# A change to a kernel

A Trainium2 kernel in Tile. Each change is traced through the code before it is run; then its result is given, and at the end why.

## The inputs

From the reference program:

~~~python
D_MODEL = 1024
BATCH = 1
SEQ = 256
DEPTH = 2
N_MIXERS = 2
CONV_WIDTH = 3
N_HEADS = 8
HEAD_DIM = 64
V_DIM = 2 * HEAD_DIM
ROPE_THETA = 500000.0
ROT_DIM = HEAD_DIM // 4
Q_BLOCK = 128
D_FF = 2816
N_EXPERTS = 8
TOP_K = 2
D_FF_EXPERT = 3584
RMS_EPS = 1e-6
N_CONV_LAYERS = (DEPTH + 1) // 2
N_ATTN_LAYERS = DEPTH // 2
kernel_name = 'hybrid_shortconv_diffattn_moe_encoder'
_drawn_inputs = setup_inputs
def setup_inputs(seed: int = 0) -> dict:
    key = jax.random.key(seed)
    ks = iter(jax.random.split(key, 32))
    D = D_MODEL
    QKV = 2 * N_HEADS * HEAD_DIM * 2 + N_HEADS * V_DIM
    def nrm(shape, scale):
        return jax.random.normal(next(ks), shape, jnp.float32) * scale
    def gain(shape):
        return 1.0 + 0.05 * jax.random.normal(next(ks), shape, jnp.float32)
    return {
        'x': jax.random.normal(next(ks), (BATCH, SEQ, D), jnp.float32),
        'positions': jnp.broadcast_to(jnp.arange(SEQ, dtype=jnp.int32), (BATCH, SEQ)),
        'norm_mix': gain((DEPTH, D)),
        'norm_ffn': gain((DEPTH, D)),
        'conv_in': nrm((N_CONV_LAYERS, D, 3 * D), D ** -0.5),
        'conv_w': nrm((N_CONV_LAYERS, CONV_WIDTH, D), CONV_WIDTH ** -0.5),
        'conv_out': nrm((N_CONV_LAYERS, D, D), D ** -0.5),
        'attn_in': nrm((N_ATTN_LAYERS, D, QKV), D ** -0.5),
        'q_norm': gain((N_ATTN_LAYERS, HEAD_DIM)),
        'k_norm': gain((N_ATTN_LAYERS, HEAD_DIM)),
        'lam_q1': nrm((N_ATTN_LAYERS, HEAD_DIM), 0.1),
        'lam_k1': nrm((N_ATTN_LAYERS, HEAD_DIM), 0.1),
        'lam_q2': nrm((N_ATTN_LAYERS, HEAD_DIM), 0.1),
        'lam_k2': nrm((N_ATTN_LAYERS, HEAD_DIM), 0.1),
        'subln': gain((N_ATTN_LAYERS, V_DIM)),
        'attn_out': nrm((N_ATTN_LAYERS, N_HEADS * V_DIM, D), (N_HEADS * V_DIM) ** -0.5),
        'ffn_w1': nrm((N_CONV_LAYERS, D, D_FF), D ** -0.5),
        'ffn_w3': nrm((N_CONV_LAYERS, D, D_FF), D ** -0.5),
        'ffn_w2': nrm((N_CONV_LAYERS, D_FF, D), D_FF ** -0.5),
        'router': nrm((N_ATTN_LAYERS, D, N_EXPERTS), D ** -0.5),
        'moe_w1': nrm((N_ATTN_LAYERS, N_EXPERTS, D, D_FF_EXPERT), D ** -0.5),
        'moe_w3': nrm((N_ATTN_LAYERS, N_EXPERTS, D, D_FF_EXPERT), D ** -0.5),
        'moe_w2': nrm((N_ATTN_LAYERS, N_EXPERTS, D_FF_EXPERT, D), D_FF_EXPERT ** -0.5),
    }
def setup_inputs(seed=0):
    import zlib
    import numpy as np
    out = dict(_drawn_inputs(seed))
    spreads = {}
    factors = {'lam_q1': 3.224, 'lam_k1': 8.0, 'lam_q2': 2.744, 'lam_k2': 5.128}
    for name, (base, spread) in spreads.items():
        noise = np.random.default_rng([zlib.crc32(name.encode()), seed]).standard_normal(out[name].shape)
        drawn = base * np.exp(spread * noise) if base else spread * noise
        out[name] = jnp.asarray(drawn.astype(out[name].dtype))
    for name, factor in factors.items():
        out[name] = (out[name] * factor).astype(out[name].dtype)
    return out
~~~

## The kernel

This version passes the check below. Parts that the changes do not touch are left out, as marked.

~~~python
import math
from contextlib import ExitStack
import numpy as np
import concourse.bass as bass
import concourse.tile as tile
from concourse import mybir
from concourse.bass import ds
from concourse._compat import with_exitstack
F32 = mybir.dt.float32
F32R = mybir.dt.float32r
I32 = mybir.dt.int32
BF16 = mybir.dt.bfloat16
AF = mybir.ActivationFunctionType
OP = mybir.AluOpType
AX = mybir.AxisListType
ET = mybir.EngineType
PSUM = bass.MemoryType.PSUM
P = 128
D = 1024
KD = D // P
NT = 256
NB = NT // P
DFF = 2816
KF = DFF // P
NE = 8
DFE = 3584
KE = DFE // P
NH = 8
HD = 64
ROT = 16
THETA = 500000.0
EPS = 1e-6
LAMBDA_INIT = 0.8 - 0.6 * math.exp(-0.3 * 1)
UNIT = 2048
RAW = 8
SPL = 4
GB = 3
HB = 1
NARROW = 64
ORDER = (0, 7, 1, 6, 2, 5, 3, 4)
WIDE = 4
def _round12(v):
    m, e = math.frexp(v)
    return math.ldexp(round(m * 4096.0), e - 12)
def _turn_parts(n):
    from fractions import Fraction
    pi = Fraction(3141592653589793238462643383279502884197169399375105820974944592307816406286,
                  10 ** 75)
    c = 1 / (2 * pi)
    out = []
    for _ in range(n):
        v = _round12(float(c))
        out.append(v)
        c -= Fraction(v)
    return out
@with_exitstack
def kernel_body(ctx: ExitStack, tc: tile.TileContext, x_in, positions, norm_mix, norm_ffn, conv_in,
                       conv_w, conv_out, attn_in, q_norm, k_norm, lam_q1, lam_k1, lam_q2, lam_k2, subln,
                       attn_out, ffn_w1, ffn_w3, ffn_w2, router, moe_w1, moe_w3, moe_w2, out):
    nc = tc.nc
    V, S, T = nc.vector, nc.scalar, nc.tensor
    const = ctx.enter_context(tc.tile_pool(name="const", bufs=1))
    small = ctx.enter_context(tc.tile_pool(name="small", bufs=2))
    rawp = ctx.enter_context(tc.tile_pool(name="raw", bufs=RAW))
    splp = ctx.enter_context(tc.tile_pool(name="spl", bufs=SPL))
    work = ctx.enter_context(tc.tile_pool(name="work", bufs=2))
    psum = ctx.enter_context(tc.tile_pool(name="psum", bufs=4, space=PSUM))
    def mm_bank(name="mm"):
        return psum.tile([P, 512], F32, name=name, tag="mm", bufs=4)
    def yd_bank(name="yd"):
        return psum.tile([P, 512], F32, name=name, tag="yd", bufs=2)
    def tp_bank(name="tp"):
        return psum.tile([P, 512], F32, name=name, tag="tp", bufs=2)
    def tok(b):
        return slice(b * P, (b + 1) * P)
    def bcast(ap, off, n):
        return bass.AP(tensor=ap.tensor, offset=ap.offset + off, ap=[[0, P], [1, n]])
    def split(hi, lo, src):
        S.activation(hi, src, AF.Copy)
        V.tensor_tensor(lo, src, hi.bitcast(F32), op=OP.subtract)
    class Stream:
        def __init__(self, units, whole=0):
            self.units = units
            self.whole = whole
            self.raw = {}
            self.spl = {}
            self.nd = 0
            self.ns = 0
            self.done = 0
        def dma_to(self, j):
            while self.nd <= min(j, len(self.units) - 1):
                src, nk, nf = self.units[self.nd]
                src = src()
                r = rawp.tile([P, UNIT], F32, name="raw", tag="raw")
                rv = r[:, :nk * nf].rearrange("p (k f) -> p k f", k=nk)
                parts = 2 if self.nd == len(self.units) - 1 else 1
                for i in range(parts):
                    k = slice(i * nk // parts, (i + 1) * nk // parts)
                    nc.sync.dma_start(rv[:, k], src[:, k])
                self.raw[self.nd] = r
                self.nd += 1
        def split_to(self, j):
            while self.ns <= min(j, len(self.units) - 1):
                i = self.ns
                self.dma_to(i)
                _, nk, nf = self.units[i]
                n = nk * nf
                r = self.raw.pop(i)
                hi = splp.tile([P, UNIT], F32R, name="whi", tag="whi")
                lo = splp.tile([P, UNIT], F32R, name="wlo", tag="wlo")
                step = n if i >= self.whole else n // 2
                for c in range(0, n, step):
                    split(hi[:, c:c + step], lo[:, c:c + step], r[:, c:c + step])
                self.spl[i] = [t[:, :n].rearrange("p (k f) -> p k f", k=nk) for t in (hi, lo)]
                self.ns += 1
                self.dma_to(i + RAW)
        def get(self, i):
            self.split_to(i)
            return self.spl[i]
        def release(self, ahead=SPL):
            self.spl.pop(self.done)
            self.done += 1
            self.split_to(self.done - 1 + ahead)
    def cols(w, c0, cw, k0, nk):
        def src():
            a = w() if callable(w) else w
            return a[k0 * P:(k0 + nk) * P, c0:c0 + cw].rearrange("(k p) f -> p k f", p=P)
        return (src, nk, cw)
    def down_units(w, k0, k1):
        return [cols(w, 0, D, k, 2) for k in range(k0, k1, 2)]
    ci, co = conv_in[0], conv_out[0]
    f1, f3, f2 = ffn_w1[0], ffn_w3[0], ffn_w2[0]
    ai, ao = attn_in[0], attn_out[0]
    units = []
    for j in range(4):
        for part in (1, 2, 0):
            units.append(cols(ci, part * D + j * 256, 256, 0, KD))
    units += down_units(co, 0, KD)
    FCH = [(c0, min(512, DFF - c0)) for c0 in range(0, DFF, 512)]
    FPARTS = [(0, 3), (3, len(FCH))]
    for n0, n1 in FPARTS:
        for c0, cw in FCH[n0:n1]:
            nk = min(KD, UNIT // cw)
            for w in (f1, f3):
                for k0 in range(0, KD, nk):
                    units.append(cols(w, c0, cw, k0, nk))
        units += down_units(f2, 4 * n0, min(4 * n1, KF))
    for c0 in (0, 1024, 2048, 512, 1536, 2560):
        for k0 in (0, 4):
            units.append(cols(ai, c0, 512, k0, 4))
    units += down_units(ao, 0, KD)
    ECH = DFE // 512
    def expert_units(w1, w3, w2):
        us = []
        for n in range(ECH):
            for w in (w1, w3):
                for k0 in (0, 4):
                    us.append(cols(w, n * 512, 512, k0, 4))
            if n >= 1:
                us += down_units(w2, 4 * n - 4, 4 * n)
        return us + down_units(w2, KE - 4, KE)
    chosen = {}
    def expert_of(i):
        if i not in chosen:
            chosen[i] = nc.values_load(chosen["tile"][0:1, i:i + 1], engines=[ET.SP], min_val=0, max_val=NE - 1)
        return chosen[i]
    def weights_of(w, i):
        return lambda: w[0, ds(expert_of(i), 1)].rearrange("o k f -> (o k) f")
    n_static = len(units)
    units += expert_units(moe_w1[0, 0], moe_w3[0, 0], moe_w2[0, 0])
    for i in range(1, NE):
        units += expert_units(*(weights_of(w, i) for w in (moe_w1, moe_w3, moe_w2)))
    st = Stream(units, n_static)
    x = const.tile([P, NB, D], F32)
    xf = x_in.rearrange("o (b p) d -> (o b) p d", p=P)
    outf = out.rearrange("o (b p) d -> (o b) p d", p=P)
    gains = {}
    def load_gain(key, ap, row, eng=nc.gpsimd):
        g = work.tile([P, D], F32, name="gain", tag="gain", bufs=1)
        eng.dma_start(g, bcast(ap, row * D, D))
        gains[key] = g
    phases = ctx.enter_context(ExitStack())
    hp = phases.enter_context(tc.tile_pool(name="hp", bufs=1))
    ph1 = ctx.enter_context(ExitStack())
    p1 = ph1.enter_context(tc.tile_pool(name="p1", bufs=1))
    p1s = ph1.enter_context(tc.tile_pool(name="p1s", bufs=1))
    jp = p1.tile([P, P], I32)
    nc.gpsimd.iota(jp, pattern=[[1, P]], base=0, channel_multiplier=-1)
    ident = const.tile([P, P], F32)
# ... lines 190 to 192 left out
    load_gain("conv", norm_mix, 0, nc.sync)
    st.dma_to(4)
    rows = p1.tile([24, P], F32)
    nc.sync.dma_start(rows, conv_w.rearrange("o l (k p) -> (o l k) p", p=P))
    posi = p1s.tile([P, NB], I32)
    nc.sync.dma_start(posi, positions.rearrange("o (b p) -> p (o b)", p=P))
    rows2 = p1.tile([3 + KD, P], F32)
# ... lines 200 to 202 left out
    nc.sync.dma_start(rows2[2:3, :], subln)
    nc.sync.dma_start(rows2[3:3 + KD, :], norm_ffn[1:2].rearrange("l (k p) -> (l k) p", p=P))
    grot = p1s.tile([P, 2, ROT], F32)
    lams = p1.tile([P, 4, HD], F32)
# ... lines 207 to 210 left out
    rsb = p1s.tile([P, KD, NE], F32)
    nc.sync.dma_start(rsb, router[0].rearrange("(k p) e -> p k e", p=P))
    st.dma_to(RAW - 1)
    warm = const.tile([P, 1], F32)
    V.memset(warm, 0.0)
    S.activation(warm, warm, AF.Silu)
    slot1 = const.tile([P, P], F32)
    nc.gpsimd.iota(slot1, pattern=[[1, P]], base=1, channel_multiplier=0, allow_small_or_imprecise_dtypes=True)
    jme = p1s.tile([P, NE, NE], F32)
    nc.gpsimd.iota(jme, pattern=[[-1, NE], [1, NE]], base=0, channel_multiplier=0,
                   allow_small_or_imprecise_dtypes=True)
    lower = const.tile([P, NE, NE], F32)
    tri = const.tile([P, P], BF16)
    ones = const.tile([P, P], BF16)
    def rsqrt(m, n, out=None):
        def t_(name, dt=F32):
            return small.tile([P, n], dt, name=name, tag=f"{name}{n}")
# ... lines 228 to 230 left out
        def times(out, a, c, y):
            if n == 1:
                V.scalar_tensor_tensor(out, a, c, y, op0=OP.mult if c is m else OP.add, op1=OP.mult)
            elif c is m:
                V.tensor_tensor(out, a, m, op=OP.mult)
                V.tensor_tensor(out, out, y, op=OP.mult)
            else:
                V.scalar_tensor_tensor(out, a, c, y, op0=OP.add, op1=OP.mult)
        r, p, q, y1 = t_("rt"), t_("rp"), t_("rq"), t_("rz")
# ... lines 240 to 242 left out
        times(y1, q, 1.875, y)
        r, p, y2 = t_("rt"), t_("rp"), t_("ry2") if out is None else out
        times(r, y1, m, y1)
        V.tensor_scalar(p, r, -0.5, 1.5, op0=OP.mult, op1=OP.add)
# ... lines 247 to 249 left out
    def squares(b, i, y, ss):
        c = slice(i * 512, (i + 1) * 512)
        S.activation(y[:, c], x[:, b, c], AF.Square, scale=D ** -0.5, accum_out=ss[:, i:i + 1])
    def norm_begin():
        return work.tile([P, D], F32, name="y", tag="y"), small.tile([P, 2], F32, name="ss", tag="ss")
    def rstd_of(ss, out=None):
        m = small.tile([P, 1], F32, name="ms", tag="ms")
        V.tensor_scalar(m, ss[:, 0:1], ss[:, 1:2], EPS, op0=OP.add, op1=OP.add)
        return rsqrt(m, 1, out)
    def norm_pre(b, key):
        y, ss = norm_begin()
        for i in range(2):
            squares(b, i, y, ss)
        rstd = rstd_of(ss)
        for i in range(2):
            c = slice(i * 512, (i + 1) * 512)
            V.scalar_tensor_tensor(y[:, c], x[:, b, c], rstd, gains[key][:, c], op0=OP.mult, op1=OP.mult)
        ys[b] = y
    def transpose4(src, c0=0):
        tp = tp_bank()
        for c in range(4):
            T.transpose(tp[:, c * P:(c + 1) * P], src[:, (c0 + c) * P:(c0 + c + 1) * P], ident)
        return tp.rearrange("p (c t) -> p c t", c=4)
    def norm_T(b, hh, hl):
        for q in range(2):
            c = slice(4 * q, 4 * q + 4)
            split(hh[:, c, tok(b)], hl[:, c, tok(b)], transpose4(ys[b], 4 * q))
    def proj(outs, xt, w, tsl, first, last, c0=0, cw=None):
        hi, lo = w
        cw = cw or hi.shape[2] // len(outs)
        nk = hi.shape[1]
        for kk in range(nk):
            *xs, c = xt(kk)
            a = xs[0][:, c, tsl]
            passes = [(a, hi), (a, lo)] + [(x[:, c, tsl], hi) for x in xs[1:]]
            for j, (l, m) in enumerate(passes):
                for i, o in enumerate(outs):
                    T.matmul(o, lhsT=l, rhs=m[:, kk, c0 + i * cw:c0 + (i + 1) * cw], start=first and kk + j == 0,
                             stop=last and kk == nk - 1 and j == len(passes) - 1)
    def whole(xs, k0=0):
        return lambda k: (*xs, k0 + k)
    def chunked(tiles, k0):
        return lambda k: (*tiles[(k0 + k) // 4], (k0 + k) % 4)
    def order(n, lead_in, lead_out):
        lead_out = min(lead_out, n - lead_in)
        seq = []
        for i0, i1, step in ((0, lead_in, lead_in), (lead_in, n - lead_out, 1), (n - lead_out, n, lead_out)):
            for i in range(i0, i1, max(step, 1)):
                for b in range(NB):
                    seq += [(b, j) for j in range(i, i + step)]
        return seq
    def add_x(b, banks, halves=(0, 1)):
        for i in halves:
            bank = banks[i]
            added = V.tensor_tensor(x[:, b, i * 512:(i + 1) * 512], bank, x[:, b, i * 512:(i + 1) * 512], op=OP.add)
        return added
    class Down:
        def __init__(self, u0, nu, xt):
            self.u0, self.nu, self.xt = u0, nu, xt
            self.banks = {}
        def step(self, b, i):
            if i == 0:
                f = yd_bank if b == 0 else mm_bank
                self.banks[b] = [f("yd0"), f("yd1")]
            proj(self.banks[b], self.xt(2 * i), st.get(self.u0 + i), tok(b), i == 0, i == self.nu - 1)
            if i == self.nu - 1:
                add_x(b, self.banks[b])
            if b == NB - 1:
                st.release()
        def last(self, b, n, then=lambda half: None, hold=False):
            for half in range(2):
                for i in range(self.nu - n, self.nu):
                    proj([self.banks[b][half]], self.xt(2 * i), st.get(self.u0 + i), tok(b), i == 0,
                         i == self.nu - 1, half * 512, 512)
                    if half == 1 and b == NB - 1 and i < self.nu - 1 and not hold:
                        st.release()
                add_x(b, self.banks[b], (half,))
                then(half)
            if b == NB - 1 and not hold:
                st.release()
    def hpair():
        return (hp.tile([P, KD, NT], F32R, name="hh", tag="hh"), hp.tile([P, KD, NT], F32R, name="hl", tag="hl"))
# ... lines 332 to 334 left out
    def spare(n):
        for _ in range(n):
            next(later, None)
    with ph1:
# ... lines 339 to 347 left out
        cw_col = const.tile([P, 24], F32)
        V.tensor_copy(cw_col, tpc[:, 0:24])
        def gtile():
            return (p1.tile([P, 4, NT], F32R, name="gh", tag="gh", bufs=GB),
                    p1.tile([P, 4, NT], F32R, name="gl", tag="gl", bufs=GB))
# ... lines 353 to 367 left out
        for j in range(4):
            pc = cproj(3 * j)
            csb = work.tile([P, 512], F32, name="csb", tag="w0")
# ... lines 371 to 373 left out
            u = work.tile([P, 2, NT], F32, name="u", tag="w1")
            V.tensor_tensor(u.rearrange("p m t -> p (m t)"), pv, csb, op=OP.mult)
            cv = work.tile([P, 2, NT], F32, name="cv", tag="w1")
# ... lines 377 to 383 left out
            z = work.tile([P, 2, NT], F32, name="z", tag="w0")
# ... lines 385 to 390 left out
        u0 = 12
# ... lines 392 to 407 left out
        for part, (n0, n1) in enumerate(FPARTS):
# ... lines 409 to 413 left out
            def ffn_unit(b, i):
# ... lines 415 to 424 left out
                if which == 1:
                    s1b[b] = work.tile([P, 512], F32, name="s1", tag="w0")
                    S.activation(s1b[b][:, :cw], o, AF.Silu)
                    return
                g = work.tile([P, 512], F32, name="g", tag="w1")
# ... lines 430 to 457 left out
    with ExitStack() as ph:
        p2 = ph.enter_context(tc.tile_pool(name="p2", bufs=1))
        qT = p2.tile([P, NH, NT], F32, name="qT")
        kT = p2.tile([P, NH, NT], F32, name="kT", tag="kT")
# ... lines 462 to 464 left out
        def qk_unit(b, i):
# ... lines 466 to 474 left out
            if name == "v":
                if j == 0:
                    vt[b] = work.tile([P, D], F32, name="vt", tag="y")
                S.activation(vt[b][:, j * 512:(j + 1) * 512], bank, AF.Copy)
                return
            if (name, b) == ("q", 0):
                ssd[j] = small.tile([P, 32], F32, name="ss32", tag="ss32")
            t = p2.tile([P, 8, HD], F32, name="qkn", tag="t2k", bufs=6)
            S.activation(t.rearrange("p a d -> p (a d)"), bank, AF.Copy)
            sq = work.tile([P, 8, HD], F32, name="sq", tag="w0")
# ... lines 485 to 488 left out
        def qk_norm(j):
            m = small.tile([P, 32], F32, name="m32", tag="m32")
            V.tensor_scalar(m, ssd[j], EPS, None, op0=OP.add)
            rstd = rsqrt(m, 32)
            H = ROT // 2
            for b in range(NB):
                for nm, o, (c, s) in (("q", 16 * b, rope_q), ("k", 16 * b + 8, rope_k)):
                    t = qkn[b, nm, j]
                    V.tensor_tensor(t, t, rstd[:, o:o + 8].unsqueeze(2).to_broadcast([P, 8, HD]), op=OP.mult)
                    rr = work.tile([P, 2, 8, ROT], F32, name="rot", tag="w0")
# ... lines 499 to 505 left out
        def qk_T(b, j):
            h = slice(4 * j, 4 * j + 4)
            tv = transpose4(qkn.pop((b, "q", j)).rearrange("p a d -> p (a d)"))
            S.activation(qT[:, h, tok(b)], tv, AF.Copy, scale=gcol2[:, 0:1])
            tv = transpose4(qkn.pop((b, "k", j)).rearrange("p a d -> p (a d)"))
            S.activation(kT[:, h, tok(b)], tv, AF.Copy, scale=gcol2[:, 1:2])
        steps = [(b, h) for h0 in (0, 4) for b in range(NB) for h in range(h0, h0 + 4)]
        av, pr, an, osb, oss = {}, {}, {}, {}, {}
        def scores(i):
            b, h = steps[i]
            nmx = small.tile([P, 2], F32, name="nmx", tag="nmx")
            p = p2.tile([P, 2, NT], F32, name="p", tag="t2k", bufs=6)
            sm = small.tile([P, 2], F32, name="sm", tag="sm", bufs=4)
# ... lines 519 to 526 left out
        def weigh(i):
            p, sm = pr.pop(i)
            r = small.tile([P, 2], F32, name="r", tag="r", bufs=4)
            V.reciprocal(r, sm)
            w = small.tile([P, 1], F32, name="w", tag="w")
            V.scalar_tensor_tensor(w, r[:, 1:2], sm[:, 0:1], neglam, op0=OP.mult, op1=OP.mult)
            a = p[:, 0, :]
            V.scalar_tensor_tensor(a, p[:, 1, :], w, p[:, 0, :], op0=OP.mult, op1=OP.add)
            an[i] = (a, r)
        def weights_T(i):
            a, r = an.pop(i)
            tp = tp_bank()
            for kb in range(NB):
                T.transpose(tp[:, kb * P:(kb + 1) * P], a[:, kb * P:(kb + 1) * P], ident)
            aT = work.tile([P, NT], F32, name="aT", tag="w0")
            S.activation(aT, tp[:, :NT], AF.Copy)
            av[i] = (aT, r, tp)
        def attend(i):
# ... lines 545 to 551 left out
            if h % 4 == 0:
                osb[b, c] = work.tile([P, 4, P], F32, name="osb", tag="w1")
                oss[b, c] = small.tile([P, 4], F32, name="os", tag="os")
# ... lines 555 to 557 left out
            if h % 4 == 3:
                m = small.tile([P, 4], F32, name="m4", tag="m4")
# ... lines 560 to 562 left out
        def o_T(b, q):
            tv = transpose4(osb.pop((b, q)).rearrange("p c e -> p (c e)"))
            o = oh[:, 4 * q:4 * q + 4, tok(b)]
            S.activation(o, tv, AF.Copy, scale=gsub)
            V.scalar_tensor_tensor(ol[:, 4 * q:4 * q + 4, tok(b)], tv, gsub, o.bitcast(F32), op0=OP.mult,
                                   op1=OP.subtract)
        def step(i):
            weights_T(i)
            if i + 1 < 16:
                weigh(i + 1)
            for n in (i + 2,):
                if n < 16:
                    scores(n)
            if i >= 1:
                attend(i - 1)
        for j, (b, i) in enumerate(order(6, SPL, 0)):
            if j == 2:
                norm_T(1, hh, hl)
# ... lines 581 to 590 left out
        for j, (b, i) in enumerate(order(5, 0, 0)):
# ... lines 592 to 598 left out
            if j == 9:
                qk_T(1, 1)
        u0 += 12
        oh, ol = hpair()
        o_T(0, 0)
        down = Down(u0, 4, lambda k0: whole((oh, ol), k0))
        for i in range(6, 16):
            step(i)
# ... lines 607 to 616 left out
        rstdm = const.tile([P, NB], F32, name="rstdm")
        rstds = [rstdm[:, b:b + 1] for b in range(NB)]
        xt = p2.tile([P, NH, NT], F32, name="xt", tag="kT").rearrange("p h k -> p (h k)")
        logit = const.tile([P, NB, NE], F32, name="logit")
        sel1 = const.tile([P, NB, NE], F32, name="sel1")
        sel = const.tile([P, NB, NE], BF16, name="sel")
        lgs, nrm, late = {}, {}, {}
        def route_half(b, q):
# ... lines 625 to 627 left out
            lg = lgs[b]
            o = (b * KD + 4 * q) * P
            late["S"] = S.activation(xt[:, o:o + 512].rearrange("p (c t) -> p c t", c=4),
                                     transpose4(x[:, b, :], 4 * q), AF.Copy)
            squares(b, q, *nrm[b])
            for k in range(4 * q, 4 * q + 4):
                o = (b * KD + k) * P
                T.matmul(lg[:, :NE], lhsT=xt[:, o:o + P], rhs=rg[:, k, :], start=k == 0, stop=k == KD - 1)
            c = slice(q * 512, (q + 1) * 512)
            V.tensor_tensor(nrm[b][0][:, c], x[:, b, c], gains["moe"][:, c], op=OP.mult)
        def rank_block(b):
# ... lines 639 to 641 left out
            gt = small.tile([P, NE, NE], F32, name="gt", tag="gt", bufs=2)
            eq = small.tile([P, NE, NE], F32, name="eq", tag="eq", bufs=2)
            V.tensor_tensor(eq, lj, le, op=OP.is_equal)
            V.tensor_tensor(gt, lj, le, op=OP.is_gt)
            V.tensor_tensor(eq, eq, lower, op=OP.mult)
            V.tensor_tensor(gt, gt, eq, op=OP.add)
            rank = small.tile([P, NE], F32, name="rank", tag="rank", bufs=2)
            V.tensor_reduce(rank, gt, axis=AX.X, op=OP.add)
            V.tensor_scalar(sel[:, b, :], rank, 1.5, None, op0=OP.is_lt)
            V.tensor_scalar(sel1[:, b, :], rank, 0.5, None, op0=OP.is_lt)
        for q in range(2):
            route_half(0, q)
        def routing(half):
            route_half(1, half)
            if half == 0:
                rank_block(0)
                rstd_of(nrm[0][1], rstds[0])
        down.last(1, 3, routing, True)
        rstd_of(nrm[1][1], rstds[1])
        rank_block(1)
        u0 += 4
    phases.close()
    p3 = ctx.enter_context(tc.tile_pool(name="p3", bufs=1))
    p3s = ctx.enter_context(tc.tile_pool(name="p3s", bufs=1))
    slotn = p3.tile([P, P], F32)
    nc.gpsimd.iota(slotn, pattern=[[0, 2], [1, NARROW]], base=1, channel_multiplier=0,
                   allow_small_or_imprecise_dtypes=True)
    eids = p3s.tile([P, NE], F32)
    nc.gpsimd.iota(eids, pattern=[[1, NE]], base=0, channel_multiplier=0, allow_small_or_imprecise_dtypes=True)
    hm = [nrm[b][0] for b in range(NB)]
    def bc(t):
        return t.unsqueeze(2).to_broadcast([P, NB, NE])
    def small2(name):
        return p3s.tile([P, NB], F32, name=name)
    def small8(name):
        return p3s.tile([P, NB, NE], F32, name=name)
# ... lines 678 to 684 left out
    def one_hot(e, slots, scale=None, table=None):
        table = posm if table is None else table
        pe = p3.tile([P, NB, P], F32, name="pe", tag="pe", bufs=2)
        for b in range(NB):
            if scale:
                late["V"] = V.tensor_scalar(pe[:, b, :], slots, table[:, b, e:e + 1], scale[b], op0=OP.is_equal,
                                            op1=OP.mult)
            else:
                V.tensor_scalar(pe[:, b, :], slots, table[:, b, e:e + 1], None, op0=OP.is_equal)
        return pe
    def gather(pe):
        xh = p3.tile([P, KD, P], F32R, name="xh", tag="xh", bufs=2)
        xl = p3.tile([P, KD, P], F32R, name="xl", tag="xl", bufs=2)
        for q in range(2):
            tp = tp_bank()
            for c in range(4):
                k = 4 * q + c
                for b in range(NB):
                    T.matmul(tp[:, c * P:(c + 1) * P], lhsT=hm[b][:, k * P:(k + 1) * P], rhs=pe[:, b, :],
                             start=b == 0, stop=b == NB - 1)
            split(xh[:, 4 * q:4 * q + 4, :], xl[:, 4 * q:4 * q + 4, :], tp.rearrange("p (c t) -> p c t", c=4))
        return xh, xl
    def gather_narrow(pe):
        xp = p3.tile([P, KD, P], F32R, name="xp", tag="xh", bufs=2)
        tp = tp_bank()
        for k in range(KD):
            for b in range(NB):
                T.matmul(tp[:, k * NARROW:(k + 1) * NARROW], lhsT=hm[b][:, k * P:(k + 1) * P], rhs=pe[:, b, :NARROW],
                         start=b == 0, stop=b == NB - 1)
        split(xp[:, :, :NARROW], xp[:, :, NARROW:], tp.rearrange("p (k t) -> p k t", k=KD))
        return (xp,)
    comb = small8("comb")
    def gates():
        m1, m2 = small2("m1"), small2("m2")
        V.tensor_reduce(m1, logit, axis=AX.X, op=OP.max)
        rest = small8("rest")
        V.scalar_tensor_tensor(rest, sel1, -3.0e38, logit, op0=OP.mult, op1=OP.add)
        V.tensor_reduce(m2, rest, axis=AX.X, op=OP.max)
        dm = small2("dm")
        V.tensor_tensor(dm, m2, m1, op=OP.subtract)
        e2 = small2("e2")
        for b in range(NB):
            S.activation(e2[:, b:b + 1], dm[:, b:b + 1], AF.Exp, scale=rstds[b])
        g1 = small2("g1")
        V.tensor_scalar(g1, e2, 1.0, None, op0=OP.add)
        V.reciprocal(g1, g1)
        g2 = small2("g2")
        V.tensor_tensor(g2, e2, g1, op=OP.mult)
        sel2 = small8("sel2")
        V.tensor_tensor(sel2, sel, sel1, op=OP.subtract)
        V.tensor_tensor(comb, sel1, bc(g1), op=OP.mult)
        V.tensor_tensor(sel2, sel2, bc(g2), op=OP.mult)
        V.tensor_tensor(comb, comb, sel2, op=OP.add)
    over = p3s.tile([P, 1], I32, name="over")
    order_i = p3s.tile([P, NE], I32, name="order_i")
    chosen["tile"] = order_i
    posr, combr = small8("posr"), small8("combr")
    caps = p3s.tile([P, NE], F32, name="caps")
    def grid(name):
        return p3s.tile([P, NE, NE], F32, name=name)
    def rank_experts():
        cn = tp_bank("cnt")
        for b in range(NB):
            T.matmul(cn[:, :NE], lhsT=ones, rhs=sel[:, b, :], start=b == 0, stop=b == NB - 1)
        cnt = p3s.tile([P, NE], F32, name="cnt")
        V.tensor_copy(cnt, cn[:, :NE])
        key = p3s.tile([P, NE], F32, name="key")
        V.tensor_copy(key, cnt)
        V.memset(key[:, 0:1], float(4 * NT))
        kj = key[:, None, :].to_broadcast([P, NE, NE])
        ke = key.unsqueeze(2).to_broadcast([P, NE, NE])
        eq, more = grid("eqc"), grid("more")
        V.tensor_tensor(eq, kj, ke, op=OP.is_equal)
        V.tensor_tensor(more, kj, ke, op=OP.is_gt)
        V.tensor_tensor(eq, eq, lower, op=OP.mult)
        V.tensor_tensor(more, more, eq, op=OP.add)
        rank = p3s.tile([P, NE], F32, name="rankc")
        V.tensor_reduce(rank, more, axis=AX.X, op=OP.add)
        V.tensor_scalar(caps, rank, WIDE - 0.5, float(P - NARROW), op0=OP.is_lt, op1=OP.mult)
        V.tensor_scalar(caps, caps, float(NARROW), None, op0=OP.add)
        at = p3s.tile([P, NE], F32, name="at")
        for i, r in enumerate(ORDER):
            V.memset(at[:, i:i + 1], float(r))
        move = grid("move")
        V.tensor_tensor(move, at.unsqueeze(2).to_broadcast([P, NE, NE]), rank[:, None, :].to_broadcast([P, NE, NE]),
                        op=OP.is_equal)
        V.tensor_tensor(eq, move, eids[:, None, :].to_broadcast([P, NE, NE]), op=OP.mult)
        order_f = p3s.tile([P, NE], F32, name="order_f")
        V.tensor_reduce(order_f, eq, axis=AX.X, op=OP.add)
        V.tensor_copy(order_i, order_f)
        for t, r in ((posm, posr), (comb, combr)):
            for b in range(NB):
                V.tensor_tensor(eq, move, t[:, b, None, :].to_broadcast([P, NE, NE]), op=OP.mult)
                V.tensor_reduce(r[:, b, :], eq, axis=AX.X, op=OP.add)
        V.tensor_tensor(cnt, cnt, caps, op=OP.subtract)
        top = p3s.tile([P, 1], F32, name="top")
        V.tensor_reduce(top, cnt, axis=AX.X, op=OP.max)
        V.tensor_scalar(top, top, 0.0, None, op0=OP.is_gt)
        V.tensor_copy(over, top)
    def route_back(pe, e, table):
        tp = tp_bank()
        for b in range(NB):
            T.transpose(tp[:, b * P:(b + 1) * P], pe[:, b, :], ident)
        for b in range(NB):
            T.matmul(tp[:, NB * P:NB * P + 1], lhsT=pe[:, b, :], rhs=table[:, b, e:e + 1], start=b == 0,
                     stop=b == NB - 1)
        pT = p3.tile([P, NT], F32R, name="pT", tag="pT", bufs=2)
        S.activation(pT, tp[:, :NT], AF.Copy)
        gate = p3s.tile([P, 1], F32, name="gate", tag="gate", bufs=2)
        V.tensor_copy(gate, tp[:, NT:NT + 1])
        return pT, gate
    def activate(h1, h3):
        g = work.tile([P, 512], F32, name="g", tag="w1")
        V.tensor_tensor(g, h3, h1, op=OP.mult)
        parts = (p3.tile([P, 4, P], F32R, name="gh3", tag="gh", bufs=3),
                 p3.tile([P, 4, P], F32R, name="gl3", tag="gl", bufs=3))
        split(*parts, transpose4(g))
        return parts
    def activate_narrow(h1, h3):
        tp = tp_bank()
        for i, h in enumerate((h1, h3)):
            for c in range(4):
                o = (4 * i + c) * NARROW
                T.matmul(tp[:, o:o + NARROW], lhsT=h[:, c * P:(c + 1) * P], rhs=fold, start=True, stop=True)
        half = 4 * NARROW
        s1 = work.tile([P, half], F32, name="s1n", tag="w1")
        S.activation(s1, tp[:, :half], AF.Silu)
        g = work.tile([P, half], F32, name="gn", tag="w1")
        V.tensor_tensor(g, tp[:, half:], s1, op=OP.mult)
        gp = p3.tile([P, 4, P], F32R, name="gp", tag="gh", bufs=3)
        split(gp[:, :, :NARROW], gp[:, :, NARROW:], g.rearrange("p (c t) -> p c t", c=4))
        return (gp,)
    def expert(s, u0, xs, hooks=(), then=None):
        narrow = len(xs) == 1
        hooks = dict(hooks)
        full = slice(0, P)
        gt = {}
        u = u0
        yb = []
        def after():
            s.release()
            if u - u0 in hooks:
                hooks[u - u0]()
        def down(n):
            nonlocal u
            if n == 0:
                yb.extend([yd_bank("y0"), yd_bank("y1")])
            for i in range(2):
                end = (n, i) == (ECH - 1, 1)
                if end and then:
                    for half in range(2):
                        proj([yb[half]], chunked(gt, 4 * n + 2 * i), s.get(u), full, False, True, half * 512, 512)
                        then(half, yb[half])
                else:
                    proj(yb, chunked(gt, 4 * n + 2 * i), s.get(u), full, n + i == 0, end)
                u += 1
                after()
        for n in range(ECH):
            h1, h3 = mm_bank("h1"), mm_bank("h3")
            for which, bank in ((1, h1), (3, h3)):
                for half in range(2):
                    proj([bank], whole(xs, 4 * half), s.get(u), full, half == 0, half == 1)
                    u += 1
                    if which == 1 and half == 1:
                        s1 = work.tile([P, 512], F32, name="s1", tag="w0")
                        S.activation(s1, h1, AF.Copy if narrow else AF.Silu)
                    if which == 3 and half == 1:
                        if narrow:
                            s3 = work.tile([P, 512], F32, name="s3", tag="w0")
                            S.activation(s3, h3, AF.Copy)
                            gt[n] = activate_narrow(s1, s3)
                        else:
                            gt[n] = activate(s1, h3)
                    after()
            if n >= 1:
                down(n - 1)
        down(ECH - 1)
        return u, yb
    class Back:
        def __init__(self, pT, gate):
            self.pT, self.gate = pT, gate
            self.yh = p3.tile([P, D], F32R, name="yh", tag="yh")
            self.yl = p3.tile([P, D], F32R, name="yl", tag="yl")
        def scale(self, i, bank):
            c = slice(i * 512, (i + 1) * 512)
            S.activation(self.yh[:, c], bank, AF.Copy, scale=self.gate)
            V.scalar_tensor_tensor(self.yl[:, c], bank, self.gate, self.yh[:, c].bitcast(F32), op0=OP.mult,
                                   op1=OP.subtract)
        def scatter(self, b, i, bank_of=yd_bank, store=False):
            c = slice(i * 512, (i + 1) * 512)
            bank = bank_of("sct")
            T.matmul(bank, lhsT=self.pT[:, tok(b)], rhs=self.yh[:, c], start=True, stop=False)
            T.matmul(bank, lhsT=self.pT[:, tok(b)], rhs=self.yl[:, c], start=False, stop=True)
            V.tensor_tensor(x[:, b, c], bank, x[:, b, c], op=OP.add)
            if store:
                nc.sync.dma_start(outf[b][:, c], x[:, b, c])
    pe = one_hot(0, slot1, rstds)
    with tc.issue_after(late["S"].ins), tc.issue_after(late["V"].ins):
        st.release()
    xs = gather(pe)
    with tc.issue_after(late["S"].ins), tc.issue_after(late["V"].ins):
        st.release()
        st.release()
    for b in range(NB):
        S.activation(hm[b], hm[b], AF.Copy, scale=rstds[b])
    pe = one_hot(0, slot1)
    fold = p3.tile([P, P], F32, name="fold")[:, :NARROW]
    V.tensor_tensor(fold, ident[:, :NARROW], ident[:, NARROW:], op=OP.add)
    last = None
    def is_wide(e):
        return ORDER[e] < WIDE
    for e in range(NE):
        box = {}
        def back(b, last=last):
            if last is not None:
                for i in range(2):
                    last.scatter(b, i)
        def early(e=e):
            if e == 0:
                gates()
                rank_experts()
        def hot(e=e, pe=pe):
            box["back"] = route_back(pe, e, combr)
            if e + 1 < NE:
                box["pe"] = one_hot(e + 1, slot1 if is_wide(e + 1) else slotn, table=posr)
        def ahead(e=e):
            if e + 1 < NE:
                box["x"] = (gather if is_wide(e + 1) else gather_narrow)(box["pe"])
        def final(half, bank, box=box):
            if half == 0:
                box["y"] = Back(*box["back"])
            box["y"].scale(half, bank)
            for b in range(NB):
                box["y"].scatter(b, half, mm_bank, store=True)
        u0, yb = expert(st, u0, xs, {1: early, 2: lambda: back(0), 4: lambda: back(1), 30: hot, 33: ahead},
                        final if e == NE - 1 else None)
        if e + 1 < NE:
            last = Back(*box["back"])
            for i in range(2):
                last.scale(i, yb[i])
            pe, xs = box["pe"], box["x"]
    flag = nc.values_load(over[0:1, 0:1], min_val=0, max_val=1)
    with tc.If(flag > 0):
        V.tensor_tensor(posm, posm, caps[:, None, :].to_broadcast([P, NB, NE]), op=OP.subtract)
        with tc.For_i(0, 2, 1):
            with tc.For_i(0, NE, 1) as ei:
                w1e = moe_w1[0, ds(ei, 1)].rearrange("o k f -> (o k) f")
                w3e = moe_w3[0, ds(ei, 1)].rearrange("o k f -> (o k) f")
                w2e = moe_w2[0, ds(ei, 1)].rearrange("o k f -> (o k) f")
                s2 = Stream(expert_units(w1e, w3e, w2e))
                pe2 = one_hot(0, slot1)
                xs2 = gather(pe2)
                pT2, gate2 = route_back(pe2, 0, comb)
                _, yb2 = expert(s2, 0, xs2)
                y2 = Back(pT2, gate2)
                for i in range(2):
                    y2.scale(i, yb2[i])
                for b in range(NB):
                    for i in range(2):
                        y2.scatter(b, i)
                for t in (posm, comb):
                    sh = p3s.tile([P, NB, NE], F32, name="sh", tag="sh")
# ... lines 947 to 952 left out
def prepare_attention(g, got):
    nc, V, S, T = g["nc"], g["V"], g["S"], g["T"]
    rsb, jme, lower, jp, tri, ones = (g[n] for n in ("rsb", "jme", "lower", "jp", "tri", "ones"))
    p1, const, posi, grot, lams, rows2 = g["p1s"], g["const"], g["posi"], g["grot"], g["lams"], g["rows2"]
    H = ROT // 2
    freq = p1.tile([P, H], F32, name="freq")
# ... lines 959 to 961 left out
    posf = p1.tile([P, NB], F32, name="posf")
    V.tensor_copy(posf, posi)
    yield
    def t16(name):
        return p1.tile([P, NB, H], F32, name=name)
# ... lines 967 to 970 left out
    a1r = p1.tile([P, NB, H], F32R, name="a1r")
# ... lines 972 to 979 left out
    it = p1.tile([P, NB, H], I32, name="it")
    ft, r = t16("ft"), t16("r")
    def whole(t):
        V.tensor_copy(it, t)
        yield
        V.tensor_copy(ft, it)
        yield
        V.tensor_tensor(t, t, ft, op=OP.subtract)
        yield
    for c in _turn_parts(6):
        for a in (a1, a2):
            V.tensor_scalar(r, a, c, None, op0=OP.mult)
            yield
            yield from whole(r)
            V.tensor_tensor(turns, turns, r, op=OP.add)
            yield
    yield from whole(turns)
    def wrap(t):
        V.tensor_scalar(ft, t, 0.5, None, op0=OP.is_gt)
        yield
        V.tensor_tensor(t, t, ft, op=OP.subtract)
        yield
        V.tensor_scalar(ft, t, -0.5, None, op0=OP.is_lt)
        yield
        V.tensor_tensor(t, t, ft, op=OP.add)
        yield
# ... lines 1006 to 1011 left out
    S.activation(sin, turns, AF.Sin, scale=2 * math.pi)
    S.activation(cos, ct, AF.Sin, scale=2 * math.pi)
# ... lines 1014 to 1016 left out
    for i in range(2):
        c = const.tile([P, NB, ROT], F32, name=f"cos{i}")
        s = const.tile([P, NB, ROT], F32, name=f"sin{i}")
# ... lines 1020 to 1032 left out
    R = rows2.shape[0]
    T.transpose(tp[:, 0:R], rows2, g["ident"][:R, :R])
    gcol2 = const.tile([P, R], F32, name="gcol2")
    V.tensor_copy(gcol2, tp[:, 0:R])
    yield
    rg = const.tile([P, KD, NE], F32, name="rg")
    V.tensor_tensor(rg, rsb, gcol2[:, 3:R].unsqueeze(2).to_broadcast([P, KD, NE]), op=OP.mult)
    yield
    V.tensor_scalar(lower, jme, 0.0, None, op0=OP.is_lt)
# ... lines 1042 to 1046 left out
    gsub = const.tile([P, 1], F32, name="gsub")
    V.tensor_scalar(gsub, gcol2[:, 2:3], 1.0 - LAMBDA_INIT, None, op0=OP.mult)
    yield
    lj = p1.tile([P, HD], F32, name="lj")
    ls = p1.tile([P, 2], F32, name="ls")
# ... lines 1052 to 1055 left out
    le = p1.tile([P, 2], F32, name="le")
    S.activation(le, ls, AF.Exp)
    neglam = const.tile([P, 1], F32, name="neglam")
# ... lines 1059 to 1063 left out
_INS = ['x', 'positions', 'norm_mix', 'norm_ffn', 'conv_in', 'conv_w', 'conv_out', 'attn_in', 'q_norm', 'k_norm',
        'lam_q1', 'lam_k1', 'lam_q2', 'lam_k2', 'subln', 'attn_out', 'ffn_w1', 'ffn_w3', 'ffn_w2', 'router',
        'moe_w1', 'moe_w3', 'moe_w2']
_OUTS = [((1, 256, 1024), 'float32')]
def kernel(**inputs):
# ... lines 1069 to 1074 left out
    for name in _INS:
        a = np.ascontiguousarray(inputs[name])
        arrays[f"in_{name}_dram"] = a
        args.append(nc.dram_tensor(f"in_{name}_dram", a.shape, _mybir.dt.from_np(a.dtype), kind="ExternalInput").ap())
    for i, (shape, dtype) in enumerate(_OUTS):
        dt = _mybir.dt.from_np(np.dtype(dtype))
        args.append(nc.dram_tensor(f"out_{i}_dram", shape, dt, kind="ExternalOutput").ap())
# ... lines 1082 to 1086 left out
~~~

## The check

Each version is built for the chip and then run in the instruction-level simulator with its race detector on. The run must end, and the outputs must be finite and agree with the reference within bounds. A version can fail by a data race, a semaphore race, a deadlock, NaN or inf, wrong values, a read of memory that it has not written, or a refusal by the build. The simulator fills memory that was never written with NaN and refuses most reads of bytes that still belong to an earlier tile. Tile gives a tile its slot at its first write; tiles of one tag take their slots in the order in which the code first writes them, while other ready work may be reordered; a deadlock over slots is found when the kernel is built.

## Change 1, to the kernel above

~~~diff
--- before.py
+++ after.py
@@ -32,8 +32,9 @@
 EPS = 1e-6
 LAMBDA_INIT = 0.8 - 0.6 * math.exp(-0.3 * 1)
 UNIT = 2048
-RAW = 8
-SPL = 4
+RAW = 9
+SPL = 5
+GT = 17
 GB = 3
 HB = 1
 NARROW = 64
@@ -91,7 +92,7 @@
             while self.nd <= min(j, len(self.units) - 1):
                 src, nk, nf = self.units[self.nd]
                 src = src()
-                r = rawp.tile([P, UNIT], F32, name="raw", tag="raw")
+                r = rawp.tile([P, UNIT], F32, name="raw", tag=f"raw{self.nd % RAW}", bufs=1)
                 rv = r[:, :nk * nf].rearrange("p (k f) -> p k f", k=nk)
                 parts = 2 if self.nd == len(self.units) - 1 else 1
                 for i in range(parts):
@@ -107,19 +108,19 @@
                 n = nk * nf
                 r = self.raw.pop(i)
                 hi = splp.tile([P, UNIT], F32R, name="whi", tag="whi")
-                lo = splp.tile([P, UNIT], F32R, name="wlo", tag="wlo")
+                lo = rawp.tile([P, UNIT], F32R, name="wlo", tag=f"raw{i % RAW}", bufs=1)
                 step = n if i >= self.whole else n // 2
                 for c in range(0, n, step):
                     split(hi[:, c:c + step], lo[:, c:c + step], r[:, c:c + step])
                 self.spl[i] = [t[:, :n].rearrange("p (k f) -> p k f", k=nk) for t in (hi, lo)]
                 self.ns += 1
-                self.dma_to(i + RAW)
         def get(self, i):
             self.split_to(i)
             return self.spl[i]
         def release(self, ahead=SPL):
             self.spl.pop(self.done)
             self.done += 1
+            self.dma_to(self.done - 1 + RAW)
             self.split_to(self.done - 1 + ahead)
     def cols(w, c0, cw, k0, nk):
         def src():
@@ -150,15 +151,15 @@
             units.append(cols(ai, c0, 512, k0, 4))
     units += down_units(ao, 0, KD)
     ECH = DFE // 512
-    def expert_units(w1, w3, w2):
+    def stage_units(up, w2):
         us = []
         for n in range(ECH):
-            for w in (w1, w3):
+            for w in up:
                 for k0 in (0, 4):
                     us.append(cols(w, n * 512, 512, k0, 4))
-            if n >= 1:
+            if n >= 1 and w2 is not None:
                 us += down_units(w2, 4 * n - 4, 4 * n)
-        return us + down_units(w2, KE - 4, KE)
+        return us + (down_units(w2, KE - 4, KE) if w2 is not None else [])
     chosen = {}
     def expert_of(i):
         if i not in chosen:
@@ -166,10 +167,17 @@
         return chosen[i]
     def weights_of(w, i):
         return lambda: w[0, ds(expert_of(i), 1)].rearrange("o k f -> (o k) f")
+    def expert_weights(i):
+        if i == 0:
+            return [w[0, 0] for w in (moe_w1, moe_w3, moe_w2)]
+        return [weights_of(w, i) for w in (moe_w1, moe_w3, moe_w2)]
     n_static = len(units)
-    units += expert_units(moe_w1[0, 0], moe_w3[0, 0], moe_w2[0, 0])
-    for i in range(1, NE):
-        units += expert_units(*(weights_of(w, i) for w in (moe_w1, moe_w3, moe_w2)))
+    w2 = None
+    for i in range(NE):
+        *up, w2_next = expert_weights(i)
+        units += stage_units(up, w2)
+        w2 = w2_next
+    units += stage_units((), w2)
     st = Stream(units, n_static)
     x = const.tile([P, NB, D], F32)
     xf = x_in.rearrange("o (b p) d -> (o b) p d", p=P)
@@ -694,7 +702,7 @@
         return pe
     def gather(pe):
         xh = p3.tile([P, KD, P], F32R, name="xh", tag="xh", bufs=2)
-        xl = p3.tile([P, KD, P], F32R, name="xl", tag="xl", bufs=2)
+        xl = p3.tile([P, KD, P], F32R, name="xl", tag="xl")
         for q in range(2):
             tp = tp_bank()
             for c in range(4):
@@ -796,8 +804,8 @@
     def activate(h1, h3):
         g = work.tile([P, 512], F32, name="g", tag="w1")
         V.tensor_tensor(g, h3, h1, op=OP.mult)
-        parts = (p3.tile([P, 4, P], F32R, name="gh3", tag="gh", bufs=3),
-                 p3.tile([P, 4, P], F32R, name="gl3", tag="gl", bufs=3))
+        parts = (p3.tile([P, 4, P], F32R, name="gh3", tag="g3", bufs=GT),
+                 p3.tile([P, 4, P], F32R, name="gl3", tag="g3", bufs=GT))
         split(*parts, transpose4(g))
         return parts
     def activate_narrow(h1, h3):
@@ -811,22 +819,20 @@
         S.activation(s1, tp[:, :half], AF.Silu)
         g = work.tile([P, half], F32, name="gn", tag="w1")
         V.tensor_tensor(g, tp[:, half:], s1, op=OP.mult)
-        gp = p3.tile([P, 4, P], F32R, name="gp", tag="gh", bufs=3)
+        gp = p3.tile([P, 4, P], F32R, name="gp", tag="g3", bufs=GT)
         split(gp[:, :, :NARROW], gp[:, :, NARROW:], g.rearrange("p (c t) -> p c t", c=4))
         return (gp,)
-    def expert(s, u0, xs, hooks=(), then=None):
-        narrow = len(xs) == 1
+    def stage(s, u0, xs, gt, hooks=(), then=None):
+        narrow = xs is not None and len(xs) == 1
         hooks = dict(hooks)
         full = slice(0, P)
-        gt = {}
+        made = {}
         u = u0
         yb = []
-        def after():
-            s.release()
-            if u - u0 in hooks:
-                hooks[u - u0]()
         def down(n):
             nonlocal u
+            if gt is None:
+                return
             if n == 0:
                 yb.extend([yd_bank("y0"), yd_bank("y1")])
             for i in range(2):
@@ -838,32 +844,36 @@
                 else:
                     proj(yb, chunked(gt, 4 * n + 2 * i), s.get(u), full, n + i == 0, end)
                 u += 1
-                after()
+                s.release()
         for n in range(ECH):
-            h1, h3 = mm_bank("h1"), mm_bank("h3")
-            for which, bank in ((1, h1), (3, h3)):
-                for half in range(2):
-                    proj([bank], whole(xs, 4 * half), s.get(u), full, half == 0, half == 1)
-                    u += 1
-                    if which == 1 and half == 1:
-                        s1 = work.tile([P, 512], F32, name="s1", tag="w0")
-                        S.activation(s1, h1, AF.Copy if narrow else AF.Silu)
-                    if which == 3 and half == 1:
-                        if narrow:
-                            s3 = work.tile([P, 512], F32, name="s3", tag="w0")
-                            S.activation(s3, h3, AF.Copy)
-                            gt[n] = activate_narrow(s1, s3)
-                        else:
-                            gt[n] = activate(s1, h3)
-                    after()
+            if xs is not None:
+                h1, h3 = mm_bank("h1"), mm_bank("h3")
+                for which, bank in ((1, h1), (3, h3)):
+                    for half in range(2):
+                        proj([bank], whole(xs, 4 * half), s.get(u), full, half == 0, half == 1)
+                        u += 1
+                        if which == 1 and half == 1:
+                            s1 = work.tile([P, 512], F32, name="s1", tag="w0")
+                            S.activation(s1, h1, AF.Copy if narrow else AF.Silu)
+                        if which == 3 and half == 1:
+                            if narrow:
+                                s3 = work.tile([P, 512], F32, name="s3", tag="w0")
+                                S.activation(s3, h3, AF.Copy)
+                                made[n] = activate_narrow(s1, s3)
+                            else:
+                                made[n] = activate(s1, h3)
+                        s.release()
+                        at = (n, 2 * (which // 3) + half)
+                        if at in hooks:
+                            hooks[at]()
             if n >= 1:
                 down(n - 1)
         down(ECH - 1)
-        return u, yb
+        return u, made, yb
     class Back:
         def __init__(self, pT, gate):
             self.pT, self.gate = pT, gate
-            self.yh = p3.tile([P, D], F32R, name="yh", tag="yh")
+            self.yh = work.tile([P, D], F32R, name="yh", tag="gain", bufs=1)
             self.yl = p3.tile([P, D], F32R, name="yl", tag="yl")
         def scale(self, i, bank):
             c = slice(i * 512, (i + 1) * 512)
@@ -893,7 +903,9 @@
     last = None
     def is_wide(e):
         return ORDER[e] < WIDE
-    for e in range(NE):
+    backs = {}
+    gt, last = None, None
+    for e in range(NE + 1):
         box = {}
         def back(b, last=last):
             if last is not None:
@@ -904,7 +916,7 @@
                 gates()
                 rank_experts()
         def hot(e=e, pe=pe):
-            box["back"] = route_back(pe, e, combr)
+            backs[e] = route_back(pe, e, combr)
             if e + 1 < NE:
                 box["pe"] = one_hot(e + 1, slot1 if is_wide(e + 1) else slotn, table=posr)
         def ahead(e=e):
@@ -912,17 +924,20 @@
                 box["x"] = (gather if is_wide(e + 1) else gather_narrow)(box["pe"])
         def final(half, bank, box=box):
             if half == 0:
-                box["y"] = Back(*box["back"])
+                box["y"] = Back(*backs.pop(NE - 1))
             box["y"].scale(half, bank)
             for b in range(NB):
                 box["y"].scatter(b, half, mm_bank, store=True)
-        u0, yb = expert(st, u0, xs, {1: early, 2: lambda: back(0), 4: lambda: back(1), 30: hot, 33: ahead},
-                        final if e == NE - 1 else None)
-        if e + 1 < NE:
-            last = Back(*box["back"])
+        if e == NE:
+            back(0)
+            back(1)
+        u0, gt, yb = stage(st, u0, xs, gt, {(0, 0): early, (0, 1): lambda: back(0), (0, 3): lambda: back(1),
+                                            (5, 1): hot, (6, 0): ahead}, final if e == NE else None)
+        if 0 < e < NE:
+            last = Back(*backs.pop(e - 1))
             for i in range(2):
                 last.scale(i, yb[i])
-            pe, xs = box["pe"], box["x"]
+        pe, xs = box.get("pe"), box.get("x")
     flag = nc.values_load(over[0:1, 0:1], min_val=0, max_val=1)
     with tc.If(flag > 0):
         V.tensor_tensor(posm, posm, caps[:, None, :].to_broadcast([P, NB, NE]), op=OP.subtract)
@@ -931,11 +946,12 @@
                 w1e = moe_w1[0, ds(ei, 1)].rearrange("o k f -> (o k) f")
                 w3e = moe_w3[0, ds(ei, 1)].rearrange("o k f -> (o k) f")
                 w2e = moe_w2[0, ds(ei, 1)].rearrange("o k f -> (o k) f")
-                s2 = Stream(expert_units(w1e, w3e, w2e))
+                s2 = Stream(stage_units((w1e, w3e), None) + stage_units((), w2e))
                 pe2 = one_hot(0, slot1)
                 xs2 = gather(pe2)
                 pT2, gate2 = route_back(pe2, 0, comb)
-                _, yb2 = expert(s2, 0, xs2)
+                u2, gt2, _ = stage(s2, 0, xs2, None)
+                _, _, yb2 = stage(s2, u2, None, gt2)
                 y2 = Back(pT2, gate2)
                 for i in range(2):
                     y2.scale(i, yb2[i])
~~~

### Trace

1. The hunks, in order.
- Constants: RAW 8→9, SPL 4→5, new GT=17; these size pools `raw` and `spl` and the new tag `g3`.
- `dma_to`: `r` gets tag `raw{nd % 9}` with `bufs=1`, nine tags of one slot each.
- `split_to`: `lo` moves from `splp` tag `wlo` to `rawp` tag `raw{i % 9}`, `bufs=1`; the trailing `dma_to(i + RAW)` is removed.
- `release`: gains `dma_to(done - 1 + RAW)`.
- `stage_units`, `expert_weights`: the down units of expert i-1 interleave with the up units of expert i.
- `gather`: `xl` loses `bufs=2` and takes the pool's 1.
- `activate`, `activate_narrow`: tags `gh`, `gl` become `g3` with 17 slots.
- `stage` replaces `expert`; `down` reads the previous stage's `gt`; hooks are keyed by (n, position).
- `Back.yh` moves to `work` tag `gain`, one slot.
- The loop runs nine stages, with `backs` and `last` delayed by one stage.
- The overflow branch runs two `stage` calls.

2. Which slot do `r` and `lo` of one unit take? Unit 0: `st.dma_to(4)` runs with `nd` = 0, so `r` has tag `raw0`, and `nc.sync.dma_start(rv[:, k], src[:, k])` is its first write. It takes the only slot of `raw0`. `split_to` takes unit 0 with `i` = 0, so `lo` has tag `raw{0 % 9}` = `raw0` too. Unit 13: both are `raw4`. The index in `dma_to` and the index in `split_to` are the same unit number, so every unit has `r` and `lo` on one tag. They are two separate `rawp.tile` calls, hence two tiles, with `bufs=1`.

3. When is `lo` first written? `split(hi, lo, src)` issues `S.activation(hi, src, AF.Copy)` and then `V.tensor_tensor(lo, src, hi.bitcast(F32), op=OP.subtract)`, with `src` = `r[:, c:c + step]`. Unit 0 has `nk` = 8, `nf` = 256, n = 2048. It is a static unit (0 < `whole`), so `step` = 1024 and c takes 0 and 1024. The instruction that first writes `lo[:, 0:1024]` reads `r[:, 0:1024]`.

4. Can that instruction get its slot? A tile gets its slot at its first write, and the slot of `raw0` is free only once `r` is released, which follows all accesses to `r`. Those accesses are the DMA, two activations and two subtracts. The subtract at c = 0 is among them and cannot run before `lo` has a slot. So the slot for `lo` waits on the release of `r`, and the release of `r` waits on the instruction that writes `lo`. The accesses at c = 1024 add a second edge: they read `r[:, 1024:2048]` after `lo` would already own the slot. For expert units `step` = n, and the single subtract still both reads `r` and first writes `lo`. No printed line makes `lo` a view of `r`; an in-place update such as `a = p[:, 0, :]` in `weigh` uses one tile, which is a different case. No second slot exists under `bufs=1`, and no order of the other work opens the cycle. This is a deadlock over slots at unit 0, found at build.

5. Does space refuse the build earlier? Per partition, before: raw 8×8 KiB, `whi` and `wlo` 4×8 KiB each, 128 KiB. After: nine tags ×8 KiB = 72 KiB and `whi` 5×8 = 40 KiB, 112 KiB, down 16 KiB for the whole kernel. In `p3`: `gh`+`gl` were 6×2 = 12 KiB, `g3` is 17×2 = 34 KiB, up 22; `xl` drops 4; `yh` drops 4 by sharing the 4 KiB `gain` slot. The expert phase nets −16+22−8 = −2 KiB, so no phase grows.

6. Unit counts. Stage 0: 7×4 = 28 up units, no down units. Stages 1 to 7: 28 up and 14 down = 42. Stage 8: `stage_units((), w2)` gives 6×2+2 = 14. The total is 28+294+14 = 336 = 8×42. In `stage`, `down` returns at once when `gt is None`, the up loop is skipped when `xs is None`, and `box.get("x")` is None after e = 7 because `ahead` stores nothing when e+1 = 8. The consumption order matches the list.

7. Prefetch through `release`. After `done` = d, `dma_to(d + 8)` loads unit d+8 on tag (d−1) mod 9, held by `lo` of unit d−1, just released; that order is sound. `split_to(d + 4)` keeps units d to d+4 live, five `whi` slots. Is `order_i` written before `expert_of(1)`? `early` fires at (0, 0) of stage 0, after one unit; unit 28 of the stage is first loaded at d = 20. The write comes first.

8. Are 17 slots of `g3` enough? ORDER gives wide at e = 0, 2, 4, 6 and narrow at 1, 3, 5, 7: 14 and 7 tiles. Slots come from a free pool per tag. Wide previous, narrow current: 14 live, `made[0]` makes 15, `made[1]` 16, then `down(0)` frees two. Narrow previous, wide current: before `down(n-1)` the count is 7−(n−1)+2(n+1) = n+10, 16 at n = 6. Both stay below 17. The overflow branch holds 14.

9. `xl` at one slot. `gather` for a wide e+1 runs at (6, 0) of a narrow stage, which reads only `xp`; the last readers of the old `xl` lie a stage back. Since wide and narrow alternate, no reader follows the new write.

10. `pT` and `gate`, two slots each. `backs[e]` is written at (5, 1) of stage e; `gate` is read by `scale` at the end of stage e+1, `pT` by `scatter` at (0, 1) and (0, 3) of stage e+2. `backs[e+2]` is written at (5, 1) of stage e+2, later than both reads.

11. `yd` banks and `yh`. The scatters at n = 0 take `yd` before `down(0)` at the end of n = 1 claims both banks; in stage 8 `back(0)` and `back(1)` precede `stage`. `yh` on `gain`: `gains["moe"]` is last read in `route_half`, before the expert loop, and each `yh` is scattered before the next `scale`. Its writer is the same ScalarE copy into F32R, still in SBUF. Lines 947 to 952 and part of `route_half` are left out and are not relied on.

12. Weighing. Steps 5 to 11 close on printed lines. Step 4 holds on every schedule and strikes at the very first split, before any matmul on weights. The forecast is that the build reports a slot deadlock on tag `raw0`, where the subtract writing `lo` needs the slot of the `r` it reads.

Verdict before the run: it deadlocks (chance of passing: 7 in 100).

### Result

The version deadlocked.

~~~text
DeadlockException: Deadlock detected!
Tile wlo_219 (needed by I-221, InstTensorTensor from kernel.py::81) is waiting for a slot of tag 'raw0' of pool 'raw' (bufs=1); all of that tag's slots are held by raw_91.
Tile gain_1243 (needed by I-1244, InstDMACopy from kernel.py::188) is waiting for a slot of tag 'gain' (without tag= or offset=, a tile's tag is its name) of pool 'work' (bufs=1); all of that tag's slots are held by gain_248.
Tile wlo_225 (needed by I-227, InstTensorTensor from kernel.py::81) is waiting for a slot of tag 'raw1' of pool 'raw' (bufs=1); all of that tag's slots are held by raw_93.
Tile wlo_231 (needed by I-233, InstTensorTensor from kernel.py::81) is waiting for a slot of tag 'raw2' of pool 'raw' (bufs=1); all of that tag's slots are held by raw_95.
Tile wlo_237 (needed by I-239, InstTensorTensor from kernel.py::81) is waiting for a slot of tag 'raw3' of pool 'raw' (bufs=1); all of that tag's slots are held by raw_97.
Tile mm_526 (needed by I-527, InstMatmult from kernel.py::369) is waiting for a slot of tag 'mm' (without tag= or offset=, a tile's tag is its name) of pool 'psum' (bufs=4); all of that tag's slots are held by mm_254, mm_324, mm_394, mm_465.
Tile wlo_243 (needed by I-245, InstTensorTensor from kernel.py::81) is waiting for a slot of tag 'raw4' of pool 'raw' (bufs=1); all of that tag's slots are held by raw_99.
Tile whi_305 (needed by I-307, InstActivation from kernel.py::80) is waiting for a slot of tag 'whi' (without tag= or offset=, a tile's tag is its name) of pool 'spl' (bufs=5); all of that tag's slots are held by whi_218, whi_224, whi_230, whi_236, whi_242.
If the tiles on a line above must be live at the same time, raise bufs= for their tag or give some of them another tag.
  line 1098, in kernel: with _tile.TileContext(nc) as tc:
~~~

## Trying a fix

Step 4 found it: tile wlo_219, first written by I-221, waits for the single slot of 'raw0' held by raw_91, which I-221 also reads. One shared nine-slot tag, with lookahead capped at eight units, supplies the spare slot; separate F32R tiles stay.

~~~diff
--- before.py
+++ after.py
@@ -90,8 +90,8 @@
             self.done = 0
         def dma_to(self, j):
-            while self.nd <= min(j, len(self.units) - 1):
+            while self.nd <= min(j, self.done + RAW - 2, len(self.units) - 1):
                 src, nk, nf = self.units[self.nd]
                 src = src()
-                r = rawp.tile([P, UNIT], F32, name="raw", tag=f"raw{self.nd % RAW}", bufs=1)
+                r = rawp.tile([P, UNIT], F32, name="raw", tag="raw")
                 rv = r[:, :nk * nf].rearrange("p (k f) -> p k f", k=nk)
                 parts = 2 if self.nd == len(self.units) - 1 else 1
@@ -109,5 +109,5 @@
                 r = self.raw.pop(i)
                 hi = splp.tile([P, UNIT], F32R, name="whi", tag="whi")
-                lo = rawp.tile([P, UNIT], F32R, name="wlo", tag=f"raw{i % RAW}", bufs=1)
+                lo = rawp.tile([P, UNIT], F32R, name="wlo", tag="raw")
                 step = n if i >= self.whole else n // 2
                 for c in range(0, n, step):
~~~

Units done to done + 7 hold at most eight slots, each as raw or as lo, so the ninth admits the next lo before its raw tile goes. Space stays at 72 KiB for raw and 40 KiB for whi. The risk is a second fault hidden so far: SPL = 5 also lengthens the lead-in of order in partly left-out phases, and PSUM banks may run short there. A pass is more likely than not. Chance of passing: 77 in 100.

The patched version passed the check.

The run confirms that the slot cycle is gone, and it shows no second fault behind `SPL = 5`, the risk that the forecast named; the patched version was not run on a chip. The patch cures the fault. It gives up the per-unit tags and one unit of prefetch: after a release, loads now reach unit `done + 7` instead of `done + 8`. The spare slot and the cap were not tested apart.

## Why change 1 failed

The rule: a tile takes its slot at its first write, and a slot comes free only after the last use of the tile that holds it. Two tiles joined in one instruction, one read and one first written, therefore need two slots. In the kernel before the change the same `split` lines were protected because `lo` had its own tag `wlo` in pool `spl`.

On a chip. The build stops while the instructions are being ordered, so no program exists and nothing reaches a chip.

The trace in hindsight. Step 4 decided it, and the run of change 1 bears it out. One aside in step 12, that the stall strikes "before any matmul on weights", is likely not borne out: the message shows four `mm` tiles holding slots, which a tile takes at its first write, so matmuls that need only `hi` were likely scheduled first. Recounted: 128 to 112 KiB, net −2 KiB in the expert phase, 336 units and at most 16 live `g3` tiles against 17 slots.

The patched version keeps `RAW = 9`, `SPL = 5`, `GT = 17`, the one-slot `xl`, `yh` on `gain` and the `stage` order, so its pass supports steps 6 and 8 to 11, in the simulator only. Step 7's prefetch in `release` also stays, but it reaches one unit less far: unit 28 is now first loaded at d = 21 instead of d = 20, still after `early`. Its tag (d−1) mod 9 no longer exists. Step 5's total of 112 KiB is unchanged by the patch.

To carry over. When a change moves a new tile onto the tag of an existing one to reuse its space, check whether one instruction reads the old tile and first writes the new one; with `bufs=1` that instruction can never get its slot, since two `tile()` calls are two tiles and not an in-place update. For any number of slots, and also where the last use of the old tile depends on the first write of the new one, the tag needs a slot for each tile still held at that write, and one more for the new tile.
